# A change to a kernel

A Trainium2 kernel in Tile for eight cores. Each change is traced through the code before it is run; then its result is given, and at the end why.

## The inputs

From the reference program:

~~~python
D_MODEL = 1024
BATCH = 1
SEQ = 1024
DEPTH = 1
GRID_W = 64
WIN_R = 8
WIN_C = 16
NA_HEADS = 8
NA_HEAD_DIM = D_MODEL // 16
NA_WIDTH = NA_HEADS * NA_HEAD_DIM
GLA_HEADS = 4
GLA_DK = D_MODEL // 16
GLA_DV = D_MODEL // 8
GLA_KEY_WIDTH = GLA_HEADS * GLA_DK
GLA_VAL_WIDTH = GLA_HEADS * GLA_DV
GLA_RANK = 16
GLA_TAU = 16.0
HGRN_HEADS = 4
HGRN_DK = 128
HGRN_DV = D_MODEL // 8
HGRN_KEY_WIDTH = HGRN_HEADS * HGRN_DK
HGRN_VAL_WIDTH = HGRN_HEADS * HGRN_DV
CHUNK = 16
N_BRANCHES = 3
PROJ_SIZES = (NA_WIDTH, NA_WIDTH, NA_WIDTH,
              GLA_KEY_WIDTH, GLA_KEY_WIDTH, GLA_VAL_WIDTH, GLA_VAL_WIDTH, 2 * GLA_RANK,
              HGRN_KEY_WIDTH, 2 * HGRN_KEY_WIDTH, HGRN_VAL_WIDTH, HGRN_VAL_WIDTH,
              N_BRANCHES * D_MODEL)
PROJ_WIDTH = sum(PROJ_SIZES)
FFN_HIDDEN = ((8 * D_MODEL // 3 + 255) // 256) * 256
N_MOD = 6
RMS_EPS = 1e-6
NEG_INF = -1e30
F_FLOOR = 1e-30
kernel_name = 'hybrid_na_gla_hgrn2_encoder'
_drawn_inputs = setup_float32
def setup_float32(seed: int = 0) -> dict:
    key = jax.random.key(0)
    ks = jax.random.split(key, 24)
    nrm = lambda k, shape, scale: jax.random.normal(k, shape, jnp.float32) * scale
    return {
        'x': nrm(ks[0], (BATCH, SEQ, D_MODEL), 1.0),
        'c': nrm(ks[1], (BATCH, D_MODEL), 1.0),
        'w_ada': nrm(ks[2], (DEPTH, D_MODEL, N_MOD * D_MODEL), D_MODEL ** -0.5),
        'b_ada': nrm(ks[3], (DEPTH, N_MOD * D_MODEL), 0.02),
        'norm1_w': 1.0 + nrm(ks[4], (DEPTH, D_MODEL), 0.02),
        'w_in': nrm(ks[5], (DEPTH, D_MODEL, PROJ_WIDTH), D_MODEL ** -0.5),
        'na_rpb': nrm(ks[6], (DEPTH, NA_HEADS, 2 * WIN_R - 1, 2 * WIN_C - 1), 0.1),
        'gla_lr_up': nrm(ks[7], (DEPTH, 2, GLA_RANK, GLA_KEY_WIDTH), GLA_RANK ** -0.5),
        'gla_lr_bias': nrm(ks[8], (DEPTH, 2, GLA_KEY_WIDTH), 0.02),
        'gla_norm_w': 1.0 + nrm(ks[9], (DEPTH, GLA_DV), 0.02),
        'hgrn_lb_logits': nrm(ks[10], (DEPTH, 2 * HGRN_KEY_WIDTH), 1.0),
        'hgrn_norm_w': 1.0 + nrm(ks[11], (DEPTH, HGRN_DV), 0.02),
        'w_proj_na': nrm(ks[12], (DEPTH, NA_WIDTH, D_MODEL), NA_WIDTH ** -0.5),
        'w_proj_gla': nrm(ks[13], (DEPTH, GLA_VAL_WIDTH, D_MODEL), GLA_VAL_WIDTH ** -0.5),
        'w_proj_hgrn': nrm(ks[14], (DEPTH, HGRN_VAL_WIDTH, D_MODEL), HGRN_VAL_WIDTH ** -0.5),
        'w_out': nrm(ks[15], (DEPTH, D_MODEL, D_MODEL), D_MODEL ** -0.5),
        'norm2_w': 1.0 + nrm(ks[16], (DEPTH, D_MODEL), 0.02),
        'w_ffn_gate': nrm(ks[17], (DEPTH, D_MODEL, FFN_HIDDEN), D_MODEL ** -0.5),
        'w_ffn_up': nrm(ks[18], (DEPTH, D_MODEL, FFN_HIDDEN), D_MODEL ** -0.5),
        'w_ffn_down': nrm(ks[19], (DEPTH, FFN_HIDDEN, D_MODEL), FFN_HIDDEN ** -0.5),
        'final_norm_w': 1.0 + nrm(ks[20], (D_MODEL,), 0.02),
    }
def setup_float32(seed=0):
    import zlib
    import numpy as np
    out = dict(_drawn_inputs(seed))
    spreads = {}
    factors = {'norm1_w': 4.489,
     'na_rpb': 79.175,
     'gla_lr_bias': 22.076,
     'gla_norm_w': 25.45,
     'hgrn_norm_w': 26.31,
     'norm2_w': 17.354,
     'final_norm_w': 24.605}
    for name, (base, spread) in spreads.items():
        noise = np.random.default_rng([zlib.crc32(name.encode()), seed]).standard_normal(out[name].shape)
        drawn = base * np.exp(spread * noise) if base else spread * noise
        out[name] = __import__('jax').numpy.asarray(drawn.astype(out[name].dtype))
    for name, factor in factors.items():
        out[name] = (out[name] * factor).astype(out[name].dtype)
    return out
def setup_inputs():
    return {k: jnp.asarray(v).astype(jnp.bfloat16) for k, v in setup_float32(0).items()}
~~~

## The kernel

This version passes the check below. Parts that the changes do not touch are left out, as marked.

~~~python
import numpy as np
import ml_dtypes
import concourse.bass as bass
from concourse import libnrt, mybir
from concourse.kernels.custom_comms.mesh import (
    tile_mesh_allgather_device,
    tile_mesh_alltoall_device,
)
BF = mybir.dt.bfloat16
F32 = mybir.dt.float32
U8 = mybir.dt.uint8
AF = mybir.ActivationFunctionType
OP = mybir.AluOpType
AX = mybir.AxisListType
CORES = ("core_a", "core_b", "hbm")
ALL = [list(range(8))]
D = 1024
FH = 2816
def input_shard_spec():
    return {
        "na_rpb": (None, CORES, None, None),
    }
# ... lines 23 to 60 left out
def kernel(tc, ins, outs):
    nc = tc.nc
    V, S, G, T, SP = nc.vector, nc.scalar, nc.gpsimd, nc.tensor, nc.sync
    out = outs[0]
    dm, ij, perm, lm, eyef = _consts()
    dm_d = nc.inline_tensor(dm, name="c_dm")
# ... lines 67 to 70 left out
    mod_g = nc.dram_tensor("mod_g", [4096], F32)
    rp_d = nc.dram_tensor("rp_d", [640], BF)
# ... lines 73 to 79 left out
    with es:
        cst = es.enter_context(tc.sbuf_pool(name="cst", bufs=1))
        pp = es.enter_context(tc.psum_pool(name="pp", bufs=1))
        def bank(dt=F32, n=512):
            return pp.tile([128, n], dt, tag="a", bufs=4, name="ps_a")
        def bank2():
            return pp.tile([128, 640], F32, tag="s2", bufs=2, name="ps_s2")
        NB = 13
        wpool = es.enter_context(tc.sbuf_pool(name="wst", bufs=NB))
        cnt = {"alloc": 0, "rel": 0}
        def slot_tile():
            assert cnt["alloc"] - NB < cnt["rel"], "slot still in use"
            cnt["alloc"] += 1
            return wpool.tile([128, 4096], BF, tag="w", name="w")
        half = cst.tile([128, 16], F32, name="half")
        G.memset(half[:], -0.5)
        dmy = cst.tile([128, 1], F32, name="dmy")
        G.memset(dmy[:], 1.0)
        early = es.enter_context(ExitStack())
        ep = early.enter_context(tc.sbuf_pool(name="early", bufs=1, side="right"))
        wa = slot_tile()[:, 0:2048].rearrange("p (k n) -> p k n", k=8)
        xr = [slot_tile()[:].rearrange("p (t n) -> p t n", t=4) for _ in range(2)]
# ... lines 102 to 108 left out
        c8 = ep.tile([8, 128], BF, name="c8")
# ... lines 110 to 114 left out
        idj = cst.tile([128, 384], BF, name="idj")
        G.dma_start(out=idj[:], in_=ij_d[:, :])
        I, J, F64 = idj[:, 0:128], idj[:, 128:256], idj[:, 256:384]
        ba = ep.tile([1, 256], BF, name="ba")
        G.dma_start(out=ba[:], in_=ins["b_ada"][:, bass.ds(pid * 256, 256)])
        eyeF = cst.tile([128, 128], F32, name="eyeF")
        eye8 = eyeF[0:8, 0:8]
        G.dma_start(out=eyeF[:], in_=eye_d[:, :])
        pm = cst.tile([128, 128], BF, name="pm")
        G.dma_start(out=pm[:], in_=perm_d[bass.ds(rev, 1), :, :].rearrange("o p n -> p (o n)"))
        nst = cst.tile([16, 128], BF, name="nst")
        G.dma_start(out=nst[0:8, :], in_=ins["norm1_w"][0].rearrange("(k p) -> k p", p=128))
        G.dma_start(out=nst[8:16, :], in_=ins["norm2_w"][0].rearrange("(k p) -> k p", p=128))
        rp = ep.tile([1, 2, 640], BF, name="rp")
        V.memset(rp[:], 0.0)
        G.dma_start(out=rp[:, 0, 64:529], in_=ins["na_rpb"][0].rearrange("o a b -> o (a b)"))
        G.tensor_tensor(out=dmy[:], in0=dmy[:], in1=half[:, 0:1], op=OP.pow)
        x = ins["x"][0]
        def load_x(t):
            row = rev * (7 - 2 * t) + t
            return SP.dma_start(out=xr[t // 4][:, t % 4, :], in_=x[bass.ds(row * 128, 128), :])
        for t in range(8):
            load_x(t)
        th = ep.tile([8, 128], F32, name="th")
        ca8 = ep.tile([8, 128], BF, name="ca8")
        S.activation(out=th[:], in_=c8[:], func=AF.Sigmoid)
        V.tensor_tensor(out=ca8[:], in0=th[:], in1=c8[:], op=OP.mult)
        psb = bank(BF, 1024)
        T.transpose(out=psb[:, 0:8], in_=ca8[:], identity=idj[0:8, 0:8])
        ca = cst.tile([128, 8], BF, name="ca")
        V.tensor_copy(out=ca[:], in_=psb[:, 0:8])
        ml = ep.tile([1, 256], F32, name="ml")
# ... lines 147 to 151 left out
        mrow = ep.tile([8, 256], F32, name="mrow")
        tile_mesh_allgather_device(tc, mrow[:], ml[:], "R p f -> S (R p) f", replica_groups=ALL)
        def after(inst, dep):
            tc.add_manual_dep(
                inst.ins, dep.ins.name,
                mybir.DependencyInfo(mybir.DependencyClass.Sync, mybir.DependencyReason.DATA),
                reason="bulk loads stay behind the modulation exchange",
            )
# ... lines 160 to 171 left out
        xo = cst.tile([128, D], BF, name="xo")
        for i, (tl, dst, src, n) in enumerate(segs):
# ... lines 174 to 178 left out
        ssq = ep.tile([128, 16], F32, name="ssq")
        rst = ep.tile([128, 16], F32, name="rst")
        def rstd(dst, src, n, eps=1e-6):
            G.tensor_scalar(out=src, in0=src, scalar1=1.0 / n, scalar2=eps, op0=OP.mult, op1=OP.add)
            G.tensor_tensor(out=dst, in0=src, in1=half[:, 0 : src.shape[1]], op=OP.pow)
        junk = ep.tile([128, D], BF, name="junk")
        xoT = ep.tile([128, 8, 128], BF, name="xoT")
        junk2 = xoT[:].rearrange("p k n -> p (k n)")
        def sumsq(eng, src, col):
            if eng is S:
                S.activation(out=junk[:], in_=src, func=AF.Square, accum_out=ssq[:, col : col + 1])
            else:
                V.scalar_tensor_tensor(
                    out=junk2, in0=src, scalar=1.0, in1=src, op0=OP.mult, op1=OP.mult,
                    accum_out=ssq[:, col : col + 1],
                )
        xoT = ep.tile([128, 8, 128], BF, name="xoT")
        def dgm(col, pmat):
            dg = ep.tile([128, 128], BF, name="dg", bufs=4)
            V.tensor_scalar_mul(out=dg[:], in0=pmat, scalar1=rst[:, col : col + 1])
            return dg
        def tmm(src, dg):
            pss = []
            for g in range(2):
                ps = bank() if g else bank2()
                for kk in range(4):
                    k = g * 4 + kk
                    T.matmul(
                        ps[:, kk * 128 : kk * 128 + 128],
                        lhsT=src[:, k * 128 : k * 128 + 128], rhs=dg[:], start=True, stop=True,
                    )
                pss.append(ps)
            return pss
        def evac(pss, col, dst):
            for g in range(2):
                i = pss[g][:, 0:512].rearrange("p (k n) -> p k n", k=4)
                if g == 0 or col % 4 == 3:
                    S.copy(out=dst(g), in_=i)
                else:
                    V.tensor_copy(out=dst(g), in_=i)
        def xsrc(t):
            return xo[:] if t == 8 else xr[t // 4][:, t % 4, :]
        def stats(*grp):
            for t in grp:
                sumsq(S if t % 2 else V, xsrc(t), t)
            rstd(rst[:, grp[0] : grp[-1] + 1], ssq[:, grp[0] : grp[-1] + 1], D)
        def xdst(t):
            return lambda g: xT[t // 4][:, g * 4 : g * 4 + 4, (t % 4) * 128 : (t % 4) * 128 + 128]
        hT = xT
        def modulate(hf):
            for k in range(8):
                if k % 8 in (3, 6, 7):
                    S.activation(out=hT[hf][:, k, :], in_=xT[hf][:, k, :], func=AF.Identity,
                                 scale=A1[:, k : k + 1], bias=ab[:, k : k + 1])
                else:
                    V.tensor_scalar(out=hT[hf][:, k, :], in0=xT[hf][:, k, :], scalar1=A1[:, k : k + 1],
                                    scalar2=ab[:, k : k + 1], op0=OP.mult, op1=OP.add)
# ... lines 236 to 253 left out
        lmk = cst.tile([128, 192], U8, name="lmk")
        G.dma_start(out=lmk[:], in_=lm_d[:, :])
        lru = cst.tile([16, 64], BF, name="lru")
# ... lines 257 to 262 left out
        lrb16 = cst.tile([128, 1], BF, name="lrb16")
# ... lines 264 to 271 left out
        nwb = cst.tile([128, 256], BF, name="nwb")
        G.dma_start(out=nwb[:, 0:128], in_=ins["gla_norm_w"][0:1, :].partition_broadcast(128))
        G.dma_start(out=nwb[:, 128:256], in_=ins["hgrn_norm_w"][0:1, :].partition_broadcast(128))
        ab = cst.tile([128, 48], F32, name="ab")
        nwc = cst.tile([128, 16], F32, name="nwc")
        A1 = cst.tile([128, 8], F32, name="A1")
        A2 = cst.tile([128, 8], F32, name="A2")
        psb = bank(BF, 1024)
        T.transpose(out=psb[:, 0:16], in_=nst[:], identity=idj[0:16, 0:16])
        V.tensor_copy(out=nwc[:], in_=psb[:, 0:16])
        ps = bank()
        for j in range(2):
            T.transpose(out=ps[:, j * 8 : j * 8 + 8], in_=mrow[:, j * 128 : j * 128 + 128], identity=eye8)
        V.tensor_copy(out=ab[:, 0:16].rearrange("p (r j) -> p j r", j=2),
                      in_=ps[:, 0:16].rearrange("p (j r) -> p j r", j=2))
        V.scalar_tensor_tensor(out=A1[:], in0=ab[:, 8:16], scalar=1.0, in1=nwc[:, 0:8], op0=OP.add, op1=OP.mult)
# ... lines 288 to 295 left out
        Gt = cst.tile([128, D], BF, name="Gt")
        braw = Gt[:, 0:896]
        msk = cst.tile([128, 1536], BF, name="msk")
# ... lines 299 to 311 left out
        hoT = cst.tile([128, 8, 128], BF, name="hoT")
        def own():
            evac(tmm(xo[:], d8), 8, lambda g: xoT[:, g * 4 : g * 4 + 4, :])
            for k in range(8):
                G.tensor_scalar(out=hoT[:, k, :], in0=xoT[:, k, :], scalar1=A1[:, k : k + 1],
                                scalar2=ab[:, k : k + 1], op0=OP.mult, op1=OP.add)
# ... lines 318 to 322 left out
        for c0 in [5664 + 512 * j for j in range(5)] + [2560, 5152, 8224]:
# ... lines 324 to 336 left out
        def pump():
            while len(wts) < len(specs) and cnt["alloc"] - NB < cnt["rel"]:
                src, k, n = specs[len(wts)]
                t = slot_tile()[:, 0 : k * n].rearrange("p (k n) -> p k n", k=k)
                SP.dma_start(out=t, in_=src)
                wts.append(t)
        def release(n=1):
            cnt["rel"] += n
            pump()
        lin = es.enter_context(ExitStack())
        lp = lin.enter_context(tc.sbuf_pool(name="lin", bufs=1, reuse_waits="tile"))
        W = (1024, 512)
        qr = [lp.tile([128, W[b]], BF, name=f"qr{b}") for b in range(2)]
        qP = [lp.tile([128, W[b]], BF, name=f"qP{b}") for b in range(2)]
        kS = [lp.tile([128, 1024], BF, name=f"kS{b}") for b in range(2)]
        Tl = [{1 << n: lp.tile([128, W[b] >> n], F32, name=f"T{b}_{n}") for n in range(8)} for b in range(2)]
        S32 = [lp.tile([128, 256], BF, name=f"S32{b}") for b in range(2)]
        PT = [lp.tile([128, 8, 128], BF, name=f"PT{b}") for b in range(2)]
        vt = lp.tile([128, 8, 336], BF, name="vt")
        for b in range(2):
            G.memset(S32[b][:], 0.0)
            G.memset(PT[b][:], 0.0)
        G.memset(kS[1][64:128, 0:512], 0.0)
        G.memset(kS[1][0:64, 512:1024], 0.0)
        send = cst.tile([128, 8, 320], BF, name="send")
        qz = lp.tile([128, D], BF, name="qz")
        kq = lp.tile([128, D], BF, name="kq")
        G.memset(qz[0:64, :], 0.0)
        lrb = cst.tile([128, 1], F32, name="lrb")
        nwh = cst.tile([128, 256], F32, name="nwh")
        def proj(c0, hf):
            ps = bank()
            for k in range(8):
                T.matmul(ps[:], lhsT=wfA[:, k, c0 : c0 + 128], rhs=hT[hf][:, k, :], start=k == 0, stop=k == 7)
            return ps
        ml2 = cst.tile([1, 512], F32, name="ml2")
        ba2 = cst.tile([1, 512], BF, name="ba2")
        G.dma_start(out=ba2[:], in_=ins["b_ada"][:, bass.ds(2048 + pid * 512, 512)])
        mrow2 = cst.tile([8, 512], F32, name="mrow2")
        a = Tl[0][1]
        def hgrn_mm(hf):
            return proj(0, hf), proj(128, hf)
        def hgrn_post(hf, pss):
            sl = slice(hf * 512, hf * 512 + 512)
            ps = pss[0]
            sg = lp.tile([128, 512], F32, tag="sg", name="sg", bufs=2)
            S.activation(out=sg[:], in_=ps[:], func=AF.Sigmoid)
            V.tensor_scalar_max(out=a[:, sl], in0=sg[:], scalar1=1e-30)
            S.activation(out=kS[0][:, sl], in_=ps[:], func=AF.Sigmoid, scale=-1.0)
            ps = pss[1]
            sg = lp.tile([128, 512], F32, tag="sg", name="sg", bufs=2)
            S.activation(out=sg[:], in_=ps[:], func=AF.Sigmoid)
            V.tensor_tensor(out=qr[0][:, sl], in0=ps[:], in1=sg[:], op=OP.mult)
            V.tensor_tensor(out=qP[0][:, sl], in0=qr[0][:, sl], in1=a[:, sl], op=OP.mult)
        def vproj(c):
            ps = bank()
            for k in range(8):
                T.matmul(ps[:, 0:336], lhsT=hT[c // 4][:, k, (c % 4) * 128 : (c % 4) * 128 + 128],
                         rhs=wfB[:, k, :], start=k == 0, stop=k == 7)
            S.copy(out=vt[:, c, :], in_=ps[:, 0:336])
        def kc(br, c):
            return kS[br][:, c * 128 : c * 128 + 128]
        def qc(src, br, c):
            b0 = c * 128 if br == 0 else (c % 4) * 128
            return src[br][:, b0 : b0 + 128]
        def small(level, src, br):
            ps = bank()
            for c in range(8):
                kk, qq = kc(br, c), qc(src, br, c)
                o = c * 32
                for b in range(4):
                    T.matmul(ps[32 * b : 32 * b + 32, o : o + 32],
                             lhsT=kk[:, 32 * b : 32 * b + 32], rhs=qq[:, 32 * b : 32 * b + 32],
                             start=True, stop=True, tile_position=(0, 32 * b))
            V.copy_predicated(
                out=S32[br][:].rearrange("p (n i) -> p n i", i=32),
                mask=lmk[:, level * 32 : level * 32 + 32].unsqueeze(1).to_broadcast([128, 8, 32]),
                data=ps[:, 0:256].rearrange("p (n i) -> p n i", i=32),
            )
        def update(h, br):
            nb = W[br] // (2 * h)
            tl = Tl[br][h]
            tv = tl[:].rearrange("p (n t) -> p n t", t=2)
            qv = qP[br][:].rearrange("p (n t h) -> p n t h", t=2, h=h)[:, :, 1, :]
            V.tensor_tensor(out=qv, in0=qv, in1=tv[:, :, 0:1].to_broadcast([128, nb, h]), op=OP.mult)
            for o in range(1024 // W[br]):
                kv = kS[br][:, o * W[br] : (o + 1) * W[br]].rearrange("p (n t h) -> p n t h", t=2, h=h)[:, :, 0, :]
                V.tensor_tensor(out=kv, in0=kv, in1=tv[:, :, 1:2].to_broadcast([128, nb, h]), op=OP.mult)
        def decays(br):
            for n in range(7):
                tv = Tl[br][1 << n][:].rearrange("p (n t) -> p n t", t=2)
                G.tensor_tensor(out=Tl[br][2 << n][:], in0=tv[:, :, 0], in1=tv[:, :, 1], op=OP.mult)
        def lin_levels(br):
            small(0, qr, br)
            yield
            for n in range(5):
                small(n + 1, qP, br)
                update(1 << n, br)
                yield
            for b in range(4):
                G.tensor_copy(out=PT[br][32 * b : 32 * b + 32, :, 32 * b : 32 * b + 32],
                              in_=S32[br][32 * b : 32 * b + 32, :].rearrange("p (c i) -> p c i", c=8))
            ps = bank()
            for c in range(8):
                kk, qq = kc(br, c), qc(qP, br, c)
                o = c * 32
                for b in (0, 64):
                    T.matmul(ps[b : b + 32, o : o + 32], lhsT=kk[:, b : b + 32],
                             rhs=qq[:, b + 32 : b + 64], start=True, stop=True, tile_position=(0, b))
            update(32, br)
            for b in (0, 64):
                S.copy(out=PT[br][b : b + 32, :, b + 32 : b + 64],
                       in_=ps[b : b + 32, 0:256].rearrange("p (c i) -> p c i", c=8))
            yield
            ps = bank()
            for c in range(8):
                kk, qq = kc(br, c), qc(qP, br, c)
                T.matmul(ps[0:64, c * 64 : c * 64 + 64], lhsT=kk[:, 0:64], rhs=qq[:, 64:128],
                         start=True, stop=True)
            update(64, br)
            S.copy(out=PT[br][0:64, :, 64:128], in_=ps[0:64, :].rearrange("p (c i) -> p c i", c=8))
            yield
        KT = [lp.tile([128, 8, 128], BF, name=f"KT{b}") for b in range(2)]
        Sb = [lp.tile([128, 8, 128], BF, name=f"Sb{b}") for b in range(2)]
        st = [[lp.tile([128, 128], F32, name=f"st{br}{i}") for i in range(4)] for br in range(2)]
        vs = [slice(192, 320), slice(64, 192)]
        so = [192, 64]
        def lin_out(br):
            psb = bank(BF, 1024)
            for c in range(4 if br else 7):
                T.transpose(out=psb[:, c * 128 : c * 128 + 128], in_=kc(br, c), identity=I)
            if br:
                psb2 = bank(BF, 1024)
                for c in range(4, 7):
                    T.transpose(out=psb2[:, c * 128 : c * 128 + 128], in_=kc(br, c), identity=I)
                V.tensor_copy(out=KT[br][:, 0:4, :], in_=psb[:, 0:512].rearrange("p (c i) -> p c i", c=4))
                S.copy(out=KT[br][:, 4:7, :], in_=psb2[:, 512:896].rearrange("p (c i) -> p c i", c=3))
            else:
                S.copy(out=KT[br][:, 0:7, :], in_=psb[:, 0:896].rearrange("p (c i) -> p c i", c=7))
            yield
            def outs(c):
                ps = bank()
                T.matmul(ps[:, 0:128], lhsT=PT[br][:, c, :], rhs=vt[:, c, vs[br]], start=True, stop=c == 0)
                if c:
                    T.matmul(ps[:, 0:128], lhsT=qc(qP, br, c), rhs=Sb[br][:, c, :], start=False, stop=True)
                slot = rev * (7 - 2 * c) + c
                S.copy(out=send[:, bass.ds(slot, 1), so[br] : so[br] + 128],
                       in_=ps[:, 0:128].unsqueeze(1))
            prod = []
            for c0, c1 in ((0, 4), (4, 7)):
                ps = bank2()
                for c in range(c0, c1):
                    T.matmul(ps[:, (c - c0) * 128 : (c - c0 + 1) * 128], lhsT=KT[br][:, c, :],
                             rhs=vt[:, c, vs[br]], start=True, stop=True)
                prod.append(ps)
            if br:
                outs(0)
            for c in range(7):
                p = prod[c // 4][:, (c % 4) * 128 : (c % 4) * 128 + 128]
                cur, nxt = st[br][c % 4], st[br][(c + 1) % 4]
                tcol = c if br == 0 else c % 4
                if c == 0:
                    V.tensor_copy(out=nxt[:], in_=p)
                else:
                    V.scalar_tensor_tensor(out=nxt[:], in0=cur[:], scalar=Tl[br][128][:, tcol : tcol + 1],
                                           in1=p, op0=OP.mult, op1=OP.add)
                if br == 1 and c == 3:
                    V.tensor_copy(out=nxt[64:128, :], in_=nxt[0:64, :])
                    V.memset(nxt[0:64, :], 0.0)
                if br:
                    G.tensor_copy(out=Sb[br][:, c + 1, :], in_=nxt[:])
                else:
                    S.copy(out=Sb[br][:, c + 1, :], in_=nxt[:])
                if br:
                    outs(c + 1)
            yield
            if br == 0:
                for c in range(8):
                    outs(c)
                    if c % 4 == 3:
                        yield
        lrT = lp.tile([16, D], BF, name="lrT")
        def gla_qk(hf):
            ps = proj(256, hf)
            o = slice(hf * 64, hf * 64 + 64)
            S.mul(out=qr[1][o, :], in_=ps[0:64, :], mul=0.125)
            S.copy(out=kS[1][o, hf * 512 : 512 + hf * 512], in_=ps[64:128, :])
        def gla_decay():
            psb = bank(BF, 1024)
            for c in range(8):
                T.transpose(out=psb[0:16, c * 128 : c * 128 + 128], in_=vt[:, c, 320:336], identity=I)
            S.copy(out=lrT[:], in_=psb[0:16, :])
            yield
            zp = bank()
            for hf in range(2):
                T.matmul(zp[hf * 64 : hf * 64 + 64, :], lhsT=lru[:],
                         rhs=lrT[:, hf * 512 : hf * 512 + 512], start=True, stop=True)
            za = lp.tile([128, 512], F32, tag="sg", bufs=2, name="za")
            zb = lp.tile([128, 512], F32, tag="sg", bufs=2, name="zb")
            S.activation(out=za[:], in_=zp[:], func=AF.Abs, bias=lrb[:])
            V.tensor_scalar(out=zb[:], in0=zp[:], scalar1=lrb[:], scalar2=0.0, op0=OP.add, op1=OP.min)
            S.activation(out=za[:], in_=za[:], func=AF.Exp, scale=-1.0)
            S.activation(out=za[:], in_=za[:], func=AF.Ln, bias=1.0)
            G.tensor_tensor(out=zb[:], in0=zb[:], in1=za[:], op=OP.subtract)
            S.activation(out=Tl[1][1][:], in_=zb[:], func=AF.Exp, scale=1.0 / 16)
        def na_qk(hf):
            sl = slice(hf * 512, hf * 512 + 512)
            ps = proj(384, hf)
            S.mul(out=qz[64:128, sl], in_=ps[0:64, :], mul=0.125)
            S.copy(out=kq[:, sl], in_=ps[:])
        nm = lp.tile([128, 8], F32, name="nm")
        sm = lp.tile([128, 8], F32, name="sm")
        ri = lp.tile([128, 8], F32, name="ri")
        def na_win(t):
            if t < 2:
                return 0, 4, (3 - t) * 128
            if t > 5:
                return 4, 4, (7 - t) * 128
            return t - 2, 5, 896
        naP = {}
        def na_a(t):
            lo, nk, b0 = na_win(t)
            ps = bank2()
            for j0 in range(0, nk, 4):
                w = min(4, nk - j0) * 128
                o = j0 * 128
                T.matmul(ps[:, o : o + w], lhsT=F64, rhs=bia[:, b0 + o : b0 + o + w], start=True, stop=False)
                T.matmul(ps[:, o : o + w], lhsT=qz[:, t * 128 : t * 128 + 128],
                         rhs=kq[:, (lo + j0) * 128 : (lo + j0) * 128 + w], start=False, stop=True)
            w = nk * 128
            V.tensor_reduce(out=nm[:, t : t + 1], in_=ps[:, 0:w], axis=AX.X, op=OP.max, negate=True)
            P = lp.tile([128, 640], BF, name="P", bufs=3)
            S.activation(out=P[:, 0:w], in_=ps[:, 0:w], func=AF.Exp, bias=nm[:, t : t + 1],
                         accum_out=sm[:, t : t + 1])
            naP[t] = P
        def na_b(t):
            lo, nk, b0 = na_win(t)
            w = nk * 128
            P = naP[t]
            V.reciprocal(out=ri[:, t : t + 1], in_=sm[:, t : t + 1])
            psb = bank(BF, 1024)
            for j in range(nk):
                T.transpose(out=psb[:, j * 128 : j * 128 + 128], in_=P[:, j * 128 : j * 128 + 128], identity=I)
            Pt = lp.tile([128, 640], BF, name="Pt", bufs=2)
            V.tensor_copy(out=Pt[:, 0:w], in_=psb[:, 0:w])
            naP[t] = Pt
        def na_c(t):
            lo, nk, b0 = na_win(t)
            Pt = naP[t]
            po = bank()
            for j in range(nk):
                T.matmul(po[:, 0:64], lhsT=Pt[:, j * 128 : j * 128 + 128], rhs=vt[:, lo + j, 0:64],
                         start=j == 0, stop=j == nk - 1)
            slot = rev * (7 - 2 * t) + t
            S.mul(out=send[:, bass.ds(slot, 1), 0:64], in_=po[:, 0:64].unsqueeze(1), mul=ri[:, t : t + 1])
        gt = cst.tile([128, 3072], BF, name="gt")
        def gates(i):
            w = wts[{5: 7, 6: 5, 7: 6}.get(i, i)]
            ps = bank()
            for k in range(8):
                T.matmul(ps[:], lhsT=hoT[:, k, :], rhs=w[:, k, :], start=k == 0, stop=k == 7)
            release()
            if i < 6:
                S.activation(out=gt[:, i * 512 : (i + 1) * 512], in_=ps[:], func=AF.Tanh, scale=0.5)
            else:
                i -= 6
                t1 = cst.tile([128, 512], F32, name="t1")
                S.activation(out=t1[:], in_=ps[:], func=AF.Tanh, scale=0.5)
                V.scalar_tensor_tensor(out=t1[:], in0=t1[:], scalar=1.0, in1=ps[:], op0=OP.add, op1=OP.mult)
                V.tensor_tensor(
                    out=Gt[:, i * 512 : i * 512 + 512].rearrange("p (h n) -> p h n", h=4),
                    in0=t1[:].rearrange("p (h n) -> p h n", h=4),
                    in1=nwh[:, i * 128 : i * 128 + 128].unsqueeze(1).to_broadcast([128, 4, 128]),
                    op=OP.mult,
                )
# ... lines 612 to 627 left out
        H = lin_levels(0)
# ... lines 629 to 633 left out
        V.tensor_copy(out=lrb[:], in_=lrb16[:])
# ... lines 635 to 640 left out
        GD = gla_decay()
        next(GD)
        V.tensor_tensor(out=bia[:, 896:1536], in0=braw[:, 128:768], in1=msk[:, 896:1536], op=OP.min)
        V.tensor_tensor(out=bia[:, 0:896], in0=braw, in1=msk[:, 0:896], op=OP.min)
        V.tensor_scalar_mul(out=nwh[:], in0=nwb[:], scalar1=0.5)
        next(H)
        gla_qk(1)
        next(GD, None)
        decays(1)
        next(H)
        na_qk(0)
        next(H)
        na_qk(1)
        next(H)
        na_a(0)
        ps0 = bank()
        for kk in range(8):
            T.matmul(ps0[0:1, :], lhsT=ca[:, kk : kk + 1], rhs=wa2[:, kk, :], start=kk == 0, stop=kk == 7)
        V.tensor_tensor(out=qP[1][:], in0=qr[1][:], in1=Tl[1][1][:], op=OP.mult)
        V.tensor_tensor(out=ml2[:], in0=ps0[0:1, :], in1=ba2[:], op=OP.add)
        tile_mesh_allgather_device(tc, mrow2[:], ml2[:], "R p f -> S (R p) f", replica_groups=ALL)
        G.dma_start(out=mod_g[:].rearrange("(r f) -> r f", r=8), in_=mrow2[:])
# ... lines 663 to 665 left out
        GL = lin_levels(1)
        HO = lin_out(0)
        for k in range(8):
            next(GL)
            if k in (0, 1, 3, 4):
                next(HO)
            if k < 6:
                na_a(k + 2)
            if k < 7:
                na_b(k + 1)
            na_c(k)
            if k in (2, 5, 6, 7):
                gates({2: 0, 5: 1, 6: 2, 7: 3}[k])
        GO = lin_out(1)
        next(GO)
        gates(4)
        for _ in GO:
            pass
        lin.close()
        early.close()
        wk = es.enter_context(tc.sbuf_pool(name="wk", bufs=1, reuse_waits="tile"))
        recv = wk.tile([128, 8, 320], BF, name="recv")
        tile_mesh_alltoall_device(tc, recv[:], send[:], replica_groups=ALL)
        rna = wk.tile([128, 8, 64], BF, name="rna")
        G.tensor_copy(out=rna[:], in_=recv[:, :, 0:64])
        g2b = wk.tile([128, D], F32, name="g2b")
        fnw = wk.tile([128, D], BF, name="fnw")
        gates(6)
        hx = wk.tile([128, 8, 129], BF, name="hx")
        g1a = wk.tile([128, 8], F32, name="g1a")
        ps = bank()
        for j in range(4):
            T.transpose(out=ps[:, j * 8 : j * 8 + 8], in_=mrow2[:, j * 128 : j * 128 + 128], identity=eye8)
        V.tensor_copy(out=ab[:, 16:48].rearrange("p (r j) -> p j r", j=4),
                      in_=ps[:, 0:32].rearrange("p (j r) -> p j r", j=4))
        V.scalar_tensor_tensor(out=A2[:], in0=ab[:, 32:40], scalar=1.0, in1=nwc[:, 8:16], op0=OP.add, op1=OP.mult)
        V.tensor_tensor(out=g1a[:], in0=A2[:], in1=ab[:, 16:24], op=OP.mult)
        V.tensor_copy(out=hx[:, :, 128:129], in_=ab[:, 24:32].unsqueeze(2))
        yT = wk.tile([128, 3, 4, 128], BF, name="yT")
        pscs = []
        for br, o in ((0, 64), (1, 192)):
# ... lines 707 to 718 left out
        ss = wk.tile([128, 8], F32, name="ss")
        rs = wk.tile([128, 8], F32, name="rs")
        y = wk.tile([128, D], BF, name="y")
        for br in range(2):
            sq = wk.tile([128, 512], F32, name="sq", bufs=2)
# ... lines 724 to 727 left out
        S.copy(out=yT[:, 0, :, :], in_=psn[:].rearrange("p (k n) -> p k n", k=4))
        xoT2 = wk.tile([128, 8, 128], BF, name="xoT2")
        S.copy(out=xoT2[:], in_=pxo[:].rearrange("p (k n) -> p k n", k=8))
        xoA = wk.tile([128, 8, 128], F32, name="xoA", tag="bigA")
        for k in range(8):
            G.tensor_scalar_mul(out=xoA[:, k, :], in0=xoT2[:, k, :], scalar1=A2[:, k : k + 1])
        G.dma_start(out=g2b[:], in_=mod_g[3072:4096].rearrange("(o n) -> o n", o=1).partition_broadcast(128))
# ... lines 735 to 739 left out
        S.activation(out=dmy[:], in_=half[:, 0:1], func=AF.Silu)
        wp, wo = wts[8:11], wts[11:13]
        mb = {}
        def wproj(b, n):
            sl = slice(n * 512, n * 512 + 512)
            ps = bank()
            for k in range(4):
                T.matmul(ps[:], lhsT=yT[:, b, k, :], rhs=wp[b][:, k, sl], start=k == 0, stop=k == 3)
            return ps
        def gated(b, n, ps):
            m = wk.tile([128, 512], BF, name=f"m{b}{n}")
            V.scalar_tensor_tensor(out=m[:], in0=gt[:, b * 1024 + n * 512 : b * 1024 + n * 512 + 512],
                                   scalar=1.0, in1=ps[:], op0=OP.add, op1=OP.mult)
            mb[b, n] = m
        def ynorm(br):
            for h in range(4):
                f = br * 512 + h * 128
                V.scalar_tensor_tensor(out=y[:, f : f + 128], in0=pscs[br][:, h * 128 : h * 128 + 128],
                                       scalar=rs[:, br * 4 + h : br * 4 + h + 1], in1=Gt[:, f : f + 128],
                                       op0=OP.mult, op1=OP.mult)
            psb = bank(BF, 1024)
            for h in range(4):
                T.transpose(out=psb[:, h * 128 : h * 128 + 128],
                            in_=y[:, br * 512 + h * 128 : br * 512 + h * 128 + 128], identity=I)
            S.copy(out=yT[:, 1 + br, :, :], in_=psb[:, 0:512].rearrange("p (k n) -> p k n", k=4))
# ... lines 765 to 773 left out
        mT = wk.tile([128, 8, 128], BF, name="mT")
# ... lines 775 to 781 left out
        x1T = wk.tile([128, 8, 128], F32, name="x1T", tag="bigB")
        sqT = wk.tile([128, 8, 128], BF, name="sqT")
        dT = wk.tile([128, 8, 128], BF, name="dT")
        onec = wk.tile([128, 1], BF, name="onec")
        G.memset(onec[:], 1.0)
        for hf in range(2):
# ... lines 788 to 801 left out
        s2 = wk.tile([128, 8], F32, name="s2")
        rbc = wk.tile([128, 128], F32, name="rbc")
        x1 = wk.tile([128, D], F32, name="x1")
        fT = wk.tile([128, 22, 128], BF, name="fT")
        pS = bank2()
        def v3(ps, n):
            return ps[:, 0 : n * 129].rearrange("p (j n) -> p j n", j=n)
        wi = 13
        for j0 in range(0, 22, 4):
# ... lines 811 to 813 left out
            pss, bs = [], wk.tile([128, 8], F32, name="bs", bufs=2)
# ... lines 815 to 835 left out
            if j0 == 4:
                psd = bank(BF, 1024)
                for k in range(8):
                    T.transpose(out=psd[:, k * 128 : k * 128 + 128], in_=dT[:, k, :], identity=I)
            ts = [wk.tile([128, 4, 128], F32, name=f"t{u}", bufs=2) for u in range(2)]
            sgl = wk.tile([128, 4, 128], BF, name="sgl", bufs=2)
            rb = rbc[:].unsqueeze(1)
            for u in range(2):
                v = v3(pss[u], n3)
                V.tensor_copy(out=bs[:, u * 4 : u * 4 + n3].unsqueeze(2), in_=v[:, :, 128:129])
                V.tensor_tensor(out=ts[u][:, 0:n3, :], in0=v[:, :, 0:128], in1=rb.to_broadcast([128, n3, 128]),
                                op=OP.mult)
                if pc is not None:
                    p = pc[:, u * 129 : u * 129 + 129]
                    V.tensor_copy(out=bs[:, u * 4 + 3 : u * 4 + 4], in_=p[:, 128:129])
                    V.tensor_tensor(out=ts[u][:, 3, :], in0=p[:, 0:128], in1=rbc[:], op=OP.mult)
                if u == 0:
                    for j in range(nj):
                        S.activation(out=sgl[:, j, :], in_=ts[0][:, j, :], func=AF.Silu, bias=bs[:, j : j + 1])
            for j in range(nj):
                V.scalar_tensor_tensor(out=fT[:, j0 + j, :], in0=ts[1][:, j, :], scalar=bs[:, 4 + j : 5 + j],
                                       in1=sgl[:, j, :], op0=OP.add, op1=OP.mult)
            if j0 == 4:
                V.tensor_tensor(out=x1[:], in0=psd[:], in1=xo[:], op=OP.add)
        pd = {(0, 0): bank(), (1, 0): bank(), (1, 256): bank()}
        wd = wts[wi : wi + 6]
        def down(j, n, lo, hi):
            T.matmul(pd[n, lo][:, 0 : hi - lo], lhsT=fT[:, j, :], rhs=wd[j // 4][:, j % 4, n * 512 + lo : n * 512 + hi],
                     start=j == 0, stop=j == 21)
        x2 = wk.tile([128, D], F32, name="x2", tag="bigA")
        z = wk.tile([128, D], F32, name="z", tag="bigB")
        jk = wk.tile([128, 512], BF, name="jk")
        def resid(n, lo, hi, col, ze):
            sl = slice(n * 512 + lo, n * 512 + hi)
            V.tensor_tensor(out=x2[:, sl], in0=pd[n, lo][:, 0 : hi - lo], in1=g2b[:, sl], op=OP.mult)
            V.tensor_tensor(out=x2[:, sl], in0=x2[:, sl], in1=x1[:, sl], op=OP.add)
            S.activation(out=jk[:, 0 : hi - lo], in_=x2[:, sl], func=AF.Square, scale=1.0 / 32,
                         accum_out=s2[:, col : col + 1])
            ze.tensor_tensor(out=z[:, sl], in0=x2[:, sl], in1=fnw[:, sl], op=OP.mult)
        for j in range(16):
            down(j, 0, 0, 512)
            down(j, 1, 0, 256)
            down(j, 1, 256, 512)
        for j in range(16, 22):
            down(j, 0, 0, 512)
        resid(0, 0, 512, 2, G)
        for j in range(16, 22):
            down(j, 1, 0, 256)
        resid(1, 0, 256, 3, G)
        V.scalar_tensor_tensor(out=s2[:, 5:6], in0=s2[:, 2:3], scalar=1e-6, in1=s2[:, 3:4], op0=OP.add, op1=OP.add)
        for j in range(16, 22):
            down(j, 1, 256, 512)
        resid(1, 256, 512, 4, V)
        V.tensor_tensor(out=s2[:, 6:7], in0=s2[:, 4:5], in1=s2[:, 5:6], op=OP.add)
        G.tensor_tensor(out=s2[:, 7:8], in0=s2[:, 6:7], in1=half[:, 0:1], op=OP.pow)
        of = wk.tile([128, D], BF, name="of")
        S.mul(out=of[:, 0:384], in_=z[:, 0:384], mul=s2[:, 7:8])
        V.tensor_scalar_mul(out=of[:, 384:D], in0=z[:, 384:D], scalar1=s2[:, 7:8])
        evs = [slot_tile()[:].rearrange("p (r f) -> p r f", r=4) for _ in range(2)]
        man.__exit__(None, None, None)
        to_phys = libnrt.logical_to_physical_core_id
        with tc.collective(replica_groups=ALL, shared_outs=[evs[0], evs[1]], sems=2) as cc:
            for arm in tc.SwitchCoreId(
                [mybir.EngineType.Pool, mybir.EngineType.SP, mybir.EngineType.Activation]
            ):
# ... lines 901 to 903 left out
                if rank:
# ... lines 905 to 908 left out
                    )
                else:
                    S.dma_start(out=out[0, 0:128, :], in_=of[:])
                    cc.wait_entry_barrier(synchronizes=[evs[0], evs[1]])
# ... lines 913 to 927 left out
~~~

## The check

Each version is built for the chip and then run in the instruction-level simulator with its race detector on. The run must end, and the outputs must be finite and agree with the reference within bounds. A version can fail by a data race, a semaphore race, a deadlock, NaN or inf, wrong values, a read of memory that it has not written, or a refusal by the build. The simulator fills memory that was never written with NaN and refuses most reads of bytes that still belong to an earlier tile. Tile gives a tile its slot at its first write; tiles of one tag take their slots in the order in which the code first writes them, while other ready work may be reordered; a deadlock over slots is found when the kernel is built.

## Change 1, to the kernel above

~~~diff
--- before.py
+++ after.py
@@ -348,7 +348,7 @@
         W = (1024, 512)
         qr = [lp.tile([128, W[b]], BF, name=f"qr{b}") for b in range(2)]
         qP = [lp.tile([128, W[b]], BF, name=f"qP{b}") for b in range(2)]
-        kS = [lp.tile([128, 1024], BF, name=f"kS{b}") for b in range(2)]
+        kS = [lp.tile([128, W[b]], BF, name=f"kS{b}") for b in range(2)]
         Tl = [{1 << n: lp.tile([128, W[b] >> n], F32, name=f"T{b}_{n}") for n in range(8)} for b in range(2)]
         S32 = [lp.tile([128, 256], BF, name=f"S32{b}") for b in range(2)]
         PT = [lp.tile([128, 8, 128], BF, name=f"PT{b}") for b in range(2)]
@@ -356,8 +356,6 @@
         for b in range(2):
             G.memset(S32[b][:], 0.0)
             G.memset(PT[b][:], 0.0)
-        G.memset(kS[1][64:128, 0:512], 0.0)
-        G.memset(kS[1][0:64, 512:1024], 0.0)
         send = cst.tile([128, 8, 320], BF, name="send")
         qz = lp.tile([128, D], BF, name="qz")
         kq = lp.tile([128, D], BF, name="kq")
@@ -394,11 +392,13 @@
                 T.matmul(ps[:, 0:336], lhsT=hT[c // 4][:, k, (c % 4) * 128 : (c % 4) * 128 + 128],
                          rhs=wfB[:, k, :], start=k == 0, stop=k == 7)
             S.copy(out=vt[:, c, :], in_=ps[:, 0:336])
-        def kc(br, c):
-            return kS[br][:, c * 128 : c * 128 + 128]
+        def prt(br, c):
+            return slice(0, 128) if br == 0 else slice(c // 4 * 64, c // 4 * 64 + 64)
         def qc(src, br, c):
             b0 = c * 128 if br == 0 else (c % 4) * 128
-            return src[br][:, b0 : b0 + 128]
+            return src[br][prt(br, c), b0 : b0 + 128]
+        def kc(br, c):
+            return qc(kS, br, c)
         def small(level, src, br):
             ps = bank()
             for c in range(8):
@@ -407,7 +407,7 @@
                 for b in range(4):
                     T.matmul(ps[32 * b : 32 * b + 32, o : o + 32],
                              lhsT=kk[:, 32 * b : 32 * b + 32], rhs=qq[:, 32 * b : 32 * b + 32],
-                             start=True, stop=True, tile_position=(0, 32 * b))
+                             start=True, stop=True, tile_position=(prt(br, c).start, 32 * b))
             V.copy_predicated(
                 out=S32[br][:].rearrange("p (n i) -> p n i", i=32),
                 mask=lmk[:, level * 32 : level * 32 + 32].unsqueeze(1).to_broadcast([128, 8, 32]),
@@ -419,9 +419,8 @@
             tv = tl[:].rearrange("p (n t) -> p n t", t=2)
             qv = qP[br][:].rearrange("p (n t h) -> p n t h", t=2, h=h)[:, :, 1, :]
             V.tensor_tensor(out=qv, in0=qv, in1=tv[:, :, 0:1].to_broadcast([128, nb, h]), op=OP.mult)
-            for o in range(1024 // W[br]):
-                kv = kS[br][:, o * W[br] : (o + 1) * W[br]].rearrange("p (n t h) -> p n t h", t=2, h=h)[:, :, 0, :]
-                V.tensor_tensor(out=kv, in0=kv, in1=tv[:, :, 1:2].to_broadcast([128, nb, h]), op=OP.mult)
+            kv = kS[br][:].rearrange("p (n t h) -> p n t h", t=2, h=h)[:, :, 0, :]
+            V.tensor_tensor(out=kv, in0=kv, in1=tv[:, :, 1:2].to_broadcast([128, nb, h]), op=OP.mult)
         def decays(br):
             for n in range(7):
                 tv = Tl[br][1 << n][:].rearrange("p (n t) -> p n t", t=2)
@@ -442,7 +441,7 @@
                 o = c * 32
                 for b in (0, 64):
                     T.matmul(ps[b : b + 32, o : o + 32], lhsT=kk[:, b : b + 32],
-                             rhs=qq[:, b + 32 : b + 64], start=True, stop=True, tile_position=(0, b))
+                             rhs=qq[:, b + 32 : b + 64], start=True, stop=True, tile_position=(prt(br, c).start, b))
             update(32, br)
             for b in (0, 64):
                 S.copy(out=PT[br][b : b + 32, :, b + 32 : b + 64],
@@ -452,75 +451,75 @@
             for c in range(8):
                 kk, qq = kc(br, c), qc(qP, br, c)
                 T.matmul(ps[0:64, c * 64 : c * 64 + 64], lhsT=kk[:, 0:64], rhs=qq[:, 64:128],
-                         start=True, stop=True)
+                         start=True, stop=True, tile_position=(prt(br, c).start, 0))
             update(64, br)
             S.copy(out=PT[br][0:64, :, 64:128], in_=ps[0:64, :].rearrange("p (c i) -> p c i", c=8))
             yield
-        KT = [lp.tile([128, 8, 128], BF, name=f"KT{b}") for b in range(2)]
+        KT = [lp.tile([128, 8, 128 >> b], BF, name=f"KT{b}") for b in range(2)]
         Sb = [lp.tile([128, 8, 128], BF, name=f"Sb{b}") for b in range(2)]
         st = [[lp.tile([128, 128], F32, name=f"st{br}{i}") for i in range(4)] for br in range(2)]
         vs = [slice(192, 320), slice(64, 192)]
         so = [192, 64]
         def lin_out(br):
-            psb = bank(BF, 1024)
-            for c in range(4 if br else 7):
-                T.transpose(out=psb[:, c * 128 : c * 128 + 128], in_=kc(br, c), identity=I)
-            if br:
-                psb2 = bank(BF, 1024)
-                for c in range(4, 7):
-                    T.transpose(out=psb2[:, c * 128 : c * 128 + 128], in_=kc(br, c), identity=I)
-                V.tensor_copy(out=KT[br][:, 0:4, :], in_=psb[:, 0:512].rearrange("p (c i) -> p c i", c=4))
-                S.copy(out=KT[br][:, 4:7, :], in_=psb2[:, 512:896].rearrange("p (c i) -> p c i", c=3))
-            else:
-                S.copy(out=KT[br][:, 0:7, :], in_=psb[:, 0:896].rearrange("p (c i) -> p c i", c=7))
-            yield
+            w = 128 >> br
+            def kt(c0, c1, eng):
+                psb = bank(BF, 1024)
+                for c in range(c0, c1):
+                    p = prt(br, c)
+                    T.transpose(out=psb[:, c * w : c * w + w], in_=kc(br, c), identity=idj[p, p])
+                (eng.copy if eng is S else eng.tensor_copy)(
+                    out=KT[br][:, c0:c1, :], in_=psb[:, c0 * w : c1 * w].rearrange("p (c i) -> p c i", i=w)
+                )
             def outs(c):
                 ps = bank()
                 T.matmul(ps[:, 0:128], lhsT=PT[br][:, c, :], rhs=vt[:, c, vs[br]], start=True, stop=c == 0)
                 if c:
-                    T.matmul(ps[:, 0:128], lhsT=qc(qP, br, c), rhs=Sb[br][:, c, :], start=False, stop=True)
+                    T.matmul(ps[:, 0:128], lhsT=qc(qP, br, c), rhs=Sb[br][prt(br, c), c, :], start=False, stop=True,
+                             tile_position=(prt(br, c).start, 0))
                 slot = rev * (7 - 2 * c) + c
                 S.copy(out=send[:, bass.ds(slot, 1), so[br] : so[br] + 128],
                        in_=ps[:, 0:128].unsqueeze(1))
+            if br:
+                kt(0, 4, V)
+                kt(4, 7, S)
+            else:
+                kt(0, 7, S)
+            yield
             prod = []
             for c0, c1 in ((0, 4), (4, 7)):
-                ps = bank2()
+                ps = bank2() if br else bank()
                 for c in range(c0, c1):
-                    T.matmul(ps[:, (c - c0) * 128 : (c - c0 + 1) * 128], lhsT=KT[br][:, c, :],
-                             rhs=vt[:, c, vs[br]], start=True, stop=True)
+                    p = prt(br, c)
+                    T.matmul(ps[p, (c - c0) * 128 : (c - c0 + 1) * 128], lhsT=KT[br][:, c, :],
+                             rhs=vt[:, c, vs[br]], start=True, stop=True, tile_position=(0, p.start))
                 prod.append(ps)
-            if br:
-                outs(0)
+            outs(0)
+            yield
             for c in range(7):
-                p = prod[c // 4][:, (c % 4) * 128 : (c % 4) * 128 + 128]
+                p = prt(br, c)
+                pd = prod[c // 4][p, (c % 4) * 128 : (c % 4) * 128 + 128]
                 cur, nxt = st[br][c % 4], st[br][(c + 1) % 4]
                 tcol = c if br == 0 else c % 4
                 if c == 0:
-                    V.tensor_copy(out=nxt[:], in_=p)
+                    V.tensor_copy(out=nxt[p, :], in_=pd)
                 else:
-                    V.scalar_tensor_tensor(out=nxt[:], in0=cur[:], scalar=Tl[br][128][:, tcol : tcol + 1],
-                                           in1=p, op0=OP.mult, op1=OP.add)
+                    V.scalar_tensor_tensor(out=nxt[p, :], in0=cur[p, :], scalar=Tl[br][128][p, tcol : tcol + 1],
+                                           in1=pd, op0=OP.mult, op1=OP.add)
                 if br == 1 and c == 3:
                     V.tensor_copy(out=nxt[64:128, :], in_=nxt[0:64, :])
-                    V.memset(nxt[0:64, :], 0.0)
+                p = prt(br, c + 1)
                 if br:
-                    G.tensor_copy(out=Sb[br][:, c + 1, :], in_=nxt[:])
+                    G.tensor_copy(out=Sb[br][p, c + 1, :], in_=nxt[p, :])
                 else:
-                    S.copy(out=Sb[br][:, c + 1, :], in_=nxt[:])
-                if br:
-                    outs(c + 1)
-            yield
-            if br == 0:
-                for c in range(8):
-                    outs(c)
-                    if c % 4 == 3:
-                        yield
+                    S.copy(out=Sb[br][p, c + 1, :], in_=nxt[p, :])
+                outs(c + 1)
+                yield
         lrT = lp.tile([16, D], BF, name="lrT")
         def gla_qk(hf):
             ps = proj(256, hf)
             o = slice(hf * 64, hf * 64 + 64)
             S.mul(out=qr[1][o, :], in_=ps[0:64, :], mul=0.125)
-            S.copy(out=kS[1][o, hf * 512 : 512 + hf * 512], in_=ps[64:128, :])
+            S.copy(out=kS[1][o, :], in_=ps[64:128, :])
         def gla_decay():
             psb = bank(BF, 1024)
             for c in range(8):
@@ -578,7 +577,10 @@
             for j in range(nk):
                 T.transpose(out=psb[:, j * 128 : j * 128 + 128], in_=P[:, j * 128 : j * 128 + 128], identity=I)
             Pt = lp.tile([128, 640], BF, name="Pt", bufs=2)
-            V.tensor_copy(out=Pt[:, 0:w], in_=psb[:, 0:w])
+            if t % 2:
+                S.copy(out=Pt[:, 0:w], in_=psb[:, 0:w])
+            else:
+                V.tensor_copy(out=Pt[:, 0:w], in_=psb[:, 0:w])
             naP[t] = Pt
         def na_c(t):
             lo, nk, b0 = na_win(t)
@@ -667,12 +669,14 @@
         HO = lin_out(0)
         for k in range(8):
             next(GL)
-            if k in (0, 1, 3, 4):
-                next(HO)
+            next(HO, None)
             if k < 6:
                 na_a(k + 2)
+            next(HO, None)
             if k < 7:
                 na_b(k + 1)
+            if 0 < k < 4:
+                next(HO, None)
             na_c(k)
             if k in (2, 5, 6, 7):
                 gates({2: 0, 5: 1, 6: 2, 7: 3}[k])
@@ -857,7 +861,7 @@
                                        in1=sgl[:, j, :], op0=OP.add, op1=OP.mult)
             if j0 == 4:
                 V.tensor_tensor(out=x1[:], in0=psd[:], in1=xo[:], op=OP.add)
-        pd = {(0, 0): bank(), (1, 0): bank(), (1, 256): bank()}
+        pd = {(0, 0): bank(), (1, 0): bank(), (1, 384): bank()}
         wd = wts[wi : wi + 6]
         def down(j, n, lo, hi):
             T.matmul(pd[n, lo][:, 0 : hi - lo], lhsT=fT[:, j, :], rhs=wd[j // 4][:, j % 4, n * 512 + lo : n * 512 + hi],
@@ -872,20 +876,16 @@
             S.activation(out=jk[:, 0 : hi - lo], in_=x2[:, sl], func=AF.Square, scale=1.0 / 32,
                          accum_out=s2[:, col : col + 1])
             ze.tensor_tensor(out=z[:, sl], in0=x2[:, sl], in1=fnw[:, sl], op=OP.mult)
-        for j in range(16):
-            down(j, 0, 0, 512)
-            down(j, 1, 0, 256)
-            down(j, 1, 256, 512)
-        for j in range(16, 22):
+        for j in range(22):
             down(j, 0, 0, 512)
         resid(0, 0, 512, 2, G)
-        for j in range(16, 22):
-            down(j, 1, 0, 256)
-        resid(1, 0, 256, 3, G)
+        for j in range(22):
+            down(j, 1, 0, 384)
+        resid(1, 0, 384, 3, V)
         V.scalar_tensor_tensor(out=s2[:, 5:6], in0=s2[:, 2:3], scalar=1e-6, in1=s2[:, 3:4], op0=OP.add, op1=OP.add)
-        for j in range(16, 22):
-            down(j, 1, 256, 512)
-        resid(1, 256, 512, 4, V)
+        for j in range(22):
+            down(j, 1, 384, 512)
+        resid(1, 384, 512, 4, V)
         V.tensor_tensor(out=s2[:, 6:7], in0=s2[:, 4:5], in1=s2[:, 5:6], op=OP.add)
         G.tensor_tensor(out=s2[:, 7:8], in0=s2[:, 6:7], in1=half[:, 0:1], op=OP.pow)
         of = wk.tile([128, D], BF, name="of")
~~~

### Trace

1. Hunks in order.
 - `kS` becomes `[128, W[b]]`, so `kS[1]` is 512 wide.
 - The two zero memsets of `kS[1]` go.
 - `prt`, `qc` and `kc` now give branch 1 a 64-partition half: rows 0–63 for c 0–3, rows 64–127 for c 4–7.
 - `small`, the 32-level and the 64-level matmuls get `tile_position` row `prt(br, c).start`. Each still uses one PSUM tile of tag "a".
 - `update` loses its `o` loop.
 - `KT[1]` is 64 wide.
 - `lin_out` is rebuilt: `kt`, `outs` with a half-height second matmul, `prod` from `bank()` for branch 0, half-height states, and more yields.
 - `gla_qk` writes `kS[1][o, :]`.
 - `na_b` uses ScalarE for odd t.
 - The driver loop calls `next(HO, None)` more often.
 - The FFN-down tail splits at 384 instead of 256 and runs whole column groups in turn.

2. `kS[1]` coverage without the memsets. Who writes it before the first read? `S.copy(out=kS[1][o, :], in_=ps[64:128, :])` with `o` = 0:64 for hf 0 and 64:128 for hf 1 fills all 128 × 512. The call `gla_qk(1)` is printed. The hf 0 call is left out, and the diff does not move it. `GL` starts after both, so no unwritten byte follows.

3. `update(h, 1)`: `kS[1][:]` with n = 512/(2h) matches `nb = W[br] // (2 * h)`. For h = 1, `Tl[1][1]` is `[128, 512]`, giving 256 pairs. For h = 64, `Tl[1][64]` is `[128, 8]`, giving 4 pairs. Branch 0 had one trip of the loop before, so it is the same.

4. `small(0, qr, 1)` in numbers. At c=0, `kk` = `kS[1][0:64, 0:128]`, and the four matmuls sit at (0,0), (0,32), (0,64), (0,96), K = 64, M = 32, N = 32. At c=3 the columns are 384:512, still rows 0–63, writing `ps[.., 96:128]`. At c=4, `kk` = `kS[1][64:128, 0:128]` at row position 64, writing `ps[0:32, 128:160]` and so on. At c=7 it is rows 64–127, writing `ps[.., 224:256]`. Operand starts 0/64 match the row position and output starts 32b match the column position, as the Trainium skill's TensorE page requires. The arithmetic equals the old zero-padded product.

5. Question: what orders the c ≤ 3 writes against the c ≥ 4 writes in that one bank? `ps = bank()` is taken once before the loop, 512 fp32, one 2 KiB bank. The c=3, b=0 matmul uses array rows 0–63 and writes quadrant 0. The c=4, b=0 matmul uses rows 64–127 and writes quadrant 0 of the same bank, four matmuls later. These are disjoint row tiles of equal size. The skill's PSUM page says different row tiles may not access one bank at the same time, that software must synchronize them, and that on one bank × quadrant they raise a collision (error at 4 or more fp32 columns; here N = 32). The TensorE page puts concurrent tiles about 4 ns apart at start, so three matmuls between are no separation. Disjoint columns do not help.

6. Does program order or Tile supply a wait? Matmuls start and complete in program order, but that does not stop their streams from overlapping. Tile gives two TensorE instructions of one tensor queue order only, which it holds sufficient except across row tiles. No semaphore or other engine sits between c=3 and c=4 in the loop. Nothing closes the question.

7. The 64-level is plainer still. c=3 writes `ps[0:64, 192:256]` from position (0,0), and the very next instruction, c=4, writes `ps[0:64, 256:320]` from (64,0): adjacent, same quadrants 0 and 1, K = M = 64. The 32-level has the same crossing: c=3 and c=4 at b=0 both write partitions 0–31, with one matmul between. Before the change every row position there was 0, so this hazard is new. It recurs in all eight `GL` stages.

8. `kt` for branch 1: c 0–3 go to one `psb`, c 4–6 to another, so row halves have separate banks. `idj[p, p]` for p = 64:128 is the lower diagonal block of `I`. Columns c·64 to 448 lie inside 1024. `T.transpose` is given no explicit position for an input starting at 64; whether the builder derives it is not printed.

9. `prod` for branch 1: K = 128, outputs at rows 0–63 or 64–127, tile (0, 0) or (0, 64), one half per `bank2`. These are column tiles only. It closes.

10. `outs(c)` for branch 1: the first matmul spans all 128 rows, the second 64 rows at 0 or 64, same bank. The rows overlap, so the two cannot occupy disjoint parts of the array. This is weaker than step 7 and is left as a minor doubt.

11. States. c=0 writes `st[1][1][0:64]`. c=3 writes `st[1][0][0:64]` and copies it to 64:128. `p` becomes 64:128, and `Sb[1][64:128, 4, :]` reads the copy. c=4 reads `cur[64:128]` of `st[1][0]`, `Tl[1][128][64:128, 0:1]` and `prod[1][64:128, 0:128]`. c=6 writes `Sb[1][64:128, 7]`. Each read half has been written, so dropping the memset loses nothing.

12. Slots: branch 0 holds two "a" banks in `prod` across yields. Between yields, each `small`, `outs`, `na_b`, `na_c` or `gates` bank is consumed before the next is taken, so three of four are live at most. Slots come from a free pool, so no cycle forms.

13. `HO` trips: 9 yields. Calls are 2 at k=0, 3 at k=1, 3 at k=2, and at k=3 the generator ends; the default `None` absorbs the rest. `outs(0)` now comes at k=0 and needs `PT[0]` complete. `PT[0]` is finished in the same `H` stage as `update(64, 0)`, which the old k=0 transposes already needed.

14. Tail: keys (0,0), (1,0), (1,384) match the `down` and `resid` calls. The widths 512, 384 and 128 cover 1024 columns, in separate banks, start at j=0 and stop at j=21. `jk` of 512 suffices. `na_b` on ScalarE reads PSUM and writes SBUF, which is legal.

15. Weighing. Values, coverage and slots trace through. The one unclosed fault is two disjoint row tiles writing one PSUM bank × quadrant without a wait, met first in `small(0, qr, 1)` and most tightly in the 64-level. The remaining uncertainty is whether the simulator's detector treats such TensorE pairs as unordered. The forecast is a PSUM bank conflict reported as a race.

Verdict before the run: it fails with a data race (chance of passing: 33 in 100).

### Result

The version failed with a data race.

~~~text
concourse.bass_interp.WorkerRaceCondition: Worker process crashed during simulation: 1 (exit code 1), 2 (exit code 1), 3 (exit code 1), 4 (exit code 1), 5 (exit code 1), 6 (exit code 1), 7 (exit code 1), 8 (exit code 1)
Worker 1 raised bass_rust.PsumBankConflict: PSUM bank conflict (core 0): PE WRITE(ps_a_989) and the earlier PE WRITE(ps_a_989) both use PSUM bank 0, partitions 0-31, and nothing orders them: the earlier instruction is PE instruction #932 and engine PE is only synchronized with PE instructions through #878. PSUM collision: two Tensor Engine matmuls from different row tiles (stationary operands at SBUF partitions 0 and 64, tiling mode 64x32) write the same PSUM bank quadrant (partitions 0-31 and 0-31) without ordering. The PE array runs different row tiles of one tiling mode concurrently; on trn [cut]
Prior Instruction I-1002 :  PE Matmult out=[dt.float32@ps_a_989_set+96:[[512, 32], [1, 32]]] in=[dt.bfloat16@qr1_345_set+384:[[512, 64], [1, 32]], dt.bfloat16@kS1_349_set+384:[[512, 64], [1, 32]]] start_tensor_calc=True stop_tensor_calc=True tile_size=(64, 32) tile_position=(0, 0) ldweights=False  layer=timed_kernel
Current Instruction I-1006 :  PE Matmult out=[dt.float32@ps_a_989_set+128:[[512, 32], [1, 32]]] in=[dt.bfloat16@qr1_345_set+32768:[[512, 64], [1, 32]], dt.bfloat16@kS1_349_set+32768:[[512, 64], [1, 32]]] start_tensor_calc=True stop_tensor_calc=True tile_size=(64, 32) tile_position=(64, 0) ldweights=False  layer=timed_kernel
Prior Instruction Traceback:
File "kernel.py", line 671, in kernel
next(GL)
File "kernel.py", line 429, in lin_levels
small(0, qr, br)
File "kernel.py", line 408, in small
T.matmul(ps[32 * b : 32 * b + 32, o : o + 32],
~~~

## Trying a fix

Step 5 found it: I-1002 is `small(0, qr, 1)` at c=3, b=0, row tile 0, offset 96; I-1006 is c=4, row tile 64, offset 128, in the same `ps_a_989`. The 32-level and 64-level repeat it; each half needs its own bank.

~~~diff
--- before.py
+++ after.py
@@ -401,17 +401,19 @@
             return qc(kS, br, c)
         def small(level, src, br):
-            ps = bank()
-            for c in range(8):
-                kk, qq = kc(br, c), qc(src, br, c)
-                o = c * 32
-                for b in range(4):
-                    T.matmul(ps[32 * b : 32 * b + 32, o : o + 32],
-                             lhsT=kk[:, 32 * b : 32 * b + 32], rhs=qq[:, 32 * b : 32 * b + 32],
-                             start=True, stop=True, tile_position=(prt(br, c).start, 32 * b))
-            V.copy_predicated(
-                out=S32[br][:].rearrange("p (n i) -> p n i", i=32),
-                mask=lmk[:, level * 32 : level * 32 + 32].unsqueeze(1).to_broadcast([128, 8, 32]),
-                data=ps[:, 0:256].rearrange("p (n i) -> p n i", i=32),
-            )
+            g = 8 >> br
+            for c0 in range(0, 8, g):
+                ps = bank()
+                for c in range(c0, c0 + g):
+                    kk, qq = kc(br, c), qc(src, br, c)
+                    o = c * 32
+                    for b in range(4):
+                        T.matmul(ps[32 * b : 32 * b + 32, o : o + 32],
+                                 lhsT=kk[:, 32 * b : 32 * b + 32], rhs=qq[:, 32 * b : 32 * b + 32],
+                                 start=True, stop=True, tile_position=(prt(br, c).start, 32 * b))
+                V.copy_predicated(
+                    out=S32[br][:, c0 * 32 : (c0 + g) * 32].rearrange("p (n i) -> p n i", i=32),
+                    mask=lmk[:, level * 32 : level * 32 + 32].unsqueeze(1).to_broadcast([128, g, 32]),
+                    data=ps[:, c0 * 32 : (c0 + g) * 32].rearrange("p (n i) -> p n i", i=32),
+                )
         def update(h, br):
             nb = W[br] // (2 * h)
@@ -436,23 +438,27 @@
                 G.tensor_copy(out=PT[br][32 * b : 32 * b + 32, :, 32 * b : 32 * b + 32],
                               in_=S32[br][32 * b : 32 * b + 32, :].rearrange("p (c i) -> p c i", c=8))
-            ps = bank()
-            for c in range(8):
-                kk, qq = kc(br, c), qc(qP, br, c)
-                o = c * 32
+            g = 8 >> br
+            for c0 in range(0, 8, g):
+                ps = bank()
+                for c in range(c0, c0 + g):
+                    kk, qq = kc(br, c), qc(qP, br, c)
+                    o = c * 32
+                    for b in (0, 64):
+                        T.matmul(ps[b : b + 32, o : o + 32], lhsT=kk[:, b : b + 32],
+                                 rhs=qq[:, b + 32 : b + 64], start=True, stop=True, tile_position=(prt(br, c).start, b))
                 for b in (0, 64):
-                    T.matmul(ps[b : b + 32, o : o + 32], lhsT=kk[:, b : b + 32],
-                             rhs=qq[:, b + 32 : b + 64], start=True, stop=True, tile_position=(prt(br, c).start, b))
+                    S.copy(out=PT[br][b : b + 32, c0 : c0 + g, b + 32 : b + 64],
+                           in_=ps[b : b + 32, c0 * 32 : (c0 + g) * 32].rearrange("p (c i) -> p c i", i=32))
             update(32, br)
-            for b in (0, 64):
-                S.copy(out=PT[br][b : b + 32, :, b + 32 : b + 64],
-                       in_=ps[b : b + 32, 0:256].rearrange("p (c i) -> p c i", c=8))
             yield
-            ps = bank()
-            for c in range(8):
-                kk, qq = kc(br, c), qc(qP, br, c)
-                T.matmul(ps[0:64, c * 64 : c * 64 + 64], lhsT=kk[:, 0:64], rhs=qq[:, 64:128],
-                         start=True, stop=True, tile_position=(prt(br, c).start, 0))
+            for c0 in range(0, 8, g):
+                ps = bank()
+                for c in range(c0, c0 + g):
+                    kk, qq = kc(br, c), qc(qP, br, c)
+                    T.matmul(ps[0:64, c * 64 : c * 64 + 64], lhsT=kk[:, 0:64], rhs=qq[:, 64:128],
+                             start=True, stop=True, tile_position=(prt(br, c).start, 0))
+                S.copy(out=PT[br][0:64, c0 : c0 + g, 64:128],
+                       in_=ps[0:64, c0 * 64 : (c0 + g) * 64].rearrange("p (c i) -> p c i", i=64))
             update(64, br)
-            S.copy(out=PT[br][0:64, :, 64:128], in_=ps[0:64, :].rearrange("p (c i) -> p c i", c=8))
             yield
         KT = [lp.tile([128, 8, 128 >> b], BF, name=f"KT{b}") for b in range(2)]
~~~

Each row half of branch 1 now writes its own tile, and a reused bank waits for the copy out of it. Branch 0 still takes one tile. With two `prod` banks and two halves in flight, four of four slots suffice, and no copy needs a later tile. The main risk is a second fault hidden so far: the transposes from partition 64, or `outs`, whose two matmuls in one bank use 128 and 64 rows. Chance of passing: 77 in 100.

The patched version passed the check.

The run confirms that with a bank for each row half of branch 1 in `small`, the 32-level and the 64-level, the detector finds no further conflict; the patched version was not run on a chip. The patch cures the fault and keeps the half-height operands. It costs branch 1 nine more copies out of PSUM. The forecast's risks, the transposes from partition 64 and `outs`, brought no fault.

## Why change 1 failed

The deciding rule is in the message and in the Trainium skill's PSUM page: two TensorE writes from different row tiles of one tiling mode may not be in one bank × quadrant at the same time, and software must order them. Before the change the zero-padded, full-height `kS[1]` kept every level product at row position 0. By that page the hazard is real on a chip as well: it measured such writes raising error 1004 at 4 or more columns, and here there are 32.

The trace in hindsight. The forecast of the trace was right. Steps 5 and 6 decided it, with the columns of step 4.

Step 7's "It recurs in all eight `GL` stages" holds: `lin_levels` yields eight times, and in the failing version each stage makes one product in one bank, namely six calls of `small`, the 32-level and the 64-level. Step 12's count of three holds in program order for the printed lines. In the patched version the two halves of a product can be in flight beside branch 0's two `prod` banks, which takes all four slots, and the build found no deadlock.

The result settles step 15's doubt: the detector does treat the pair as unordered. The failing run stopped too early to settle step 10's doubt, but the patched version keeps those lines of `outs` and the check raised nothing there. Step 8's transposes without a position are also unchanged there and passed.

To carry over. When a change cuts a matmul's contraction to partition halves, so that row tile positions differ, check that no two row tiles of one tiling mode write one PSUM bank × quadrant with nothing but queue order between them, even at disjoint columns.
